# A change to a kernel

A Trainium2 kernel in Tile. Each change is traced through the code before it is run; then its result is given, and at the end why.

## The inputs

From the reference program:

~~~python
D_MODEL = 1024
BATCH = 1
SEQ = 512
DEPTH = 2
HEAD_DIM = 64
CONV_CH = 256
CONV_K = 31
SC_CH = 256
SC_K = 3
SWA_Q_HEADS = 4
SWA_KV_HEADS = 2
WINDOW = 128
BLOCK = 128
FOX_HEADS = 4
N_BUCKETS = 32
MAX_DISTANCE = 128
D_FF = 2816
N_BRANCH = 4
EPS = 1e-6
NEG_INF = -1e30
SWA_COLS = (SWA_Q_HEADS + 2 * SWA_KV_HEADS) * HEAD_DIM
FOX_COLS = 3 * FOX_HEADS * HEAD_DIM + FOX_HEADS
_SIZES = (CONV_CH, CONV_CH,
          SC_CH, SC_CH, SC_CH,
          SWA_Q_HEADS * HEAD_DIM, SWA_KV_HEADS * HEAD_DIM, SWA_KV_HEADS * HEAD_DIM,
          FOX_HEADS * HEAD_DIM, FOX_HEADS * HEAD_DIM, FOX_HEADS * HEAD_DIM, FOX_HEADS,
          N_BRANCH * D_MODEL)
SPLITS = tuple(int(s) for s in np.cumsum(_SIZES)[:-1])
IN_COLS = int(sum(_SIZES))
kernel_name = "hybrid_gated_conformer_shortconv_swa_fox"
_drawn_inputs = setup_inputs
def setup_inputs(seed: int = 0) -> dict:
    key = jax.random.key(seed)
    ks = jax.random.split(key, 32)
    L, D = DEPTH, D_MODEL
    return {
        "x": _normal(ks[0], (BATCH, SEQ, D), 1.0),
        "rel_bias": _normal(ks[1], (N_BUCKETS, SWA_Q_HEADS), 0.5),
        "ffn1_norm": 1.0 + _normal(ks[2], (L, D), 0.05),
        "ffn1_w_gate": _normal(ks[3], (L, D, D_FF), D ** -0.5),
        "ffn1_w_up": _normal(ks[4], (L, D, D_FF), D ** -0.5),
        "ffn1_w_down": _normal(ks[5], (L, D_FF, D), D_FF ** -0.5),
        "mix_norm": 1.0 + _normal(ks[6], (L, D), 0.05),
        "w_in": _normal(ks[7], (L, D, IN_COLS), D ** -0.5),
        "b_forget": 3.0 + _normal(ks[8], (L, FOX_HEADS), 0.5),
        "conf_dw": _normal(ks[9], (L, CONV_K, CONV_CH), CONV_K ** -0.5),
        "conf_dw_b": _normal(ks[10], (L, CONV_CH), 0.02),
        "conf_ln_g": 1.0 + _normal(ks[11], (L, CONV_CH), 0.05),
        "conf_ln_b": _normal(ks[12], (L, CONV_CH), 0.02),
        "conf_w_out": _normal(ks[13], (L, CONV_CH, D), CONV_CH ** -0.5),
        "sc_conv": _normal(ks[14], (L, SC_K, SC_CH), SC_K ** -0.5),
        "sc_w_out": _normal(ks[15], (L, SC_CH, D), SC_CH ** -0.5),
        "swa_q_norm": 1.0 + _normal(ks[16], (L, HEAD_DIM), 0.05),
        "swa_k_norm": 1.0 + _normal(ks[17], (L, HEAD_DIM), 0.05),
        "swa_sink": _normal(ks[18], (L, SWA_Q_HEADS), 0.5),
        "swa_w_o": _normal(ks[19], (L, SWA_Q_HEADS * HEAD_DIM, D), (SWA_Q_HEADS * HEAD_DIM) ** -0.5),
        "fox_q_norm": 1.0 + _normal(ks[20], (L, HEAD_DIM), 0.05),
        "fox_k_norm": 1.0 + _normal(ks[21], (L, HEAD_DIM), 0.05),
        "fox_w_o": _normal(ks[22], (L, FOX_HEADS * HEAD_DIM, D), (FOX_HEADS * HEAD_DIM) ** -0.5),
        "w_out": _normal(ks[23], (L, D, D), D ** -0.5),
        "ffn2_norm": 1.0 + _normal(ks[24], (L, D), 0.05),
        "ffn2_w_gate": _normal(ks[25], (L, D, D_FF), D ** -0.5),
        "ffn2_w_up": _normal(ks[26], (L, D, D_FF), D ** -0.5),
        "ffn2_w_down": _normal(ks[27], (L, D_FF, D), D_FF ** -0.5),
    }
def setup_inputs(seed=0):
    import zlib
    import numpy as np
    out = dict(_drawn_inputs(seed))
    spreads = {}
    factors = {'conf_dw_b': 3.4,
     'conf_ln_b': 7.088,
     'swa_q_norm': 8.0,
     'swa_k_norm': 8.0,
     'swa_sink': 29.626,
     'fox_q_norm': 6.609,
     'fox_k_norm': 5.872}
    for name, (base, spread) in spreads.items():
        noise = np.random.default_rng([zlib.crc32(name.encode()), seed]).standard_normal(out[name].shape)
        drawn = base * np.exp(spread * noise) if base else spread * noise
        out[name] = __import__('jax').numpy.asarray(drawn.astype(out[name].dtype))
    for name, factor in factors.items():
        out[name] = (out[name] * factor).astype(out[name].dtype)
    return out
~~~

## The kernel

This version passes the check below. Parts that the changes do not touch are left out, as marked.

~~~python
from collections import deque
from contextlib import ExitStack
import numpy as np
import concourse.bass as bass
from concourse import mybir
F32 = mybir.dt.float32
F32R = mybir.dt.float32r
BF16 = mybir.dt.bfloat16
I32 = mybir.dt.int32
AF = mybir.ActivationFunctionType
ALU = mybir.AluOpType
AX = mybir.AxisListType
P = 128
S = 512
NB = 4
D = 1024
# ... lines 17 to 23 stand in the diff
O_DW = 24
O_DWB = O_DW + 62
O_LNG = O_DWB + 2
O_LNB = O_LNG + 2
O_SC = O_LNB + 2
O_AQ = O_SC + 6
O_AK, O_FQ, O_FK = O_AQ + 1, O_AQ + 2, O_AQ + 3
O_SK = O_AK + 3
O_BF = O_SK + 4
NPAR = O_BF + 4
C_ONE = 0
C_ID = 128
# ... lines 36 to 38 left out
C_OH = 641
C_NEG = C_OH + 384
NCST = C_NEG + 384
SWA_PAIRS = ((0, 2), (1, 3))
NMM = 4
ZORDER = ("ca0", "cb0", "ca1", "cb1", "sc0", "A", "sx0", "sb0", "V", "sc1", "F", "sx1", "sb1")
GROUPS = {"A": 384, "V": 388, "F": 512}
NMM = 4
def _trunk(tc, xin, wst, wa, wv, wf, par, relb, cst, out):
    nc = tc.nc
    ctx = ExitStack()
    odd = ctx.enter_context(tc.tile_pool(name="odd", bufs=1))
# ... lines 51 to 60 stand in the diff
    def PSB():
        uid[0] += 1
        return psp.tile([P, S], F32, tag="bg", bufs=8 - NMM, name=f"bg_{uid[0]}")
    def TP():
        return T([P, S], F32, "tp", 4)
    def SP():
        return T([P, S], F32, "sp", 3)
# ... lines 68 to 74 stand in the diff
    def step(g):
        try:
            next(g)
            return True
        except StopIteration:
            return False
    def spawn(g):
        if step(g):
            active.append(g)
    def tick(start=0, nsmall=0):
        active[:] = [g for g in list(active) if step(g)]
        for _ in range(start):
            if waiting:
                spawn(waiting.popleft())
        for _ in range(nsmall):
            if small:
                small.popleft()()
    V, A = nc.vector, nc.scalar
    mm = nc.tensor.matmul
    unit = [None]
    after_unit = mybir.DependencyInfo(mybir.DependencyClass.Sync, mybir.DependencyReason.DATA)
    def stt(o, i0, s, i1, a, b):
        return V.scalar_tensor_tensor(out=o, in0=i0, scalar=s, in1=i1, op0=a, op1=b)
    def ts(o, i0, s1, s2, a, b=None):
        if b is None:
            V.tensor_scalar(out=o, in0=i0, scalar1=s1, scalar2=None, op0=a)
        else:
            V.tensor_scalar(out=o, in0=i0, scalar1=s1, scalar2=s2, op0=a, op1=b)
    x = [T([P, S], F32, f"x{k}") for k in range(KD)]
    pt_ = T([P, 2 * NPAR], F32, "par")
    ct = T([P, C_OH], F32, "cst")
    nc.sync.dma_start(pt_, par)
    ones = ct[:, C_ONE:C_ONE + P]
    one = ct[:, C_1:C_1 + 1]
    ident = ct[:, C_ID:C_ID + P]
    tri = ct[:, C_TRI:C_TRI + 2 * P]
    def pc(l, o, n=1):
# ... lines 112 to 151 stand in the diff
            for i in range(2):
                nc.sync.dma_start(ts_[i][0][:, sl], wst[i, :, sl])
            for k in (1, 2, 3) if h == 0 else (4, 5, 6, 7):
                nc.sync.dma_start(x[k], xin[:, k, :])
        nc.sync.dma_start(ct, cst[:, 0:C_OH])
        norm_split(st, 0)
        for h in range(2):
            sl = slice(512 * h, 512 * h + 512)
            for t in ts_:
# ... lines 161 to 172 stand in the diff
        mm(ps, lhsT=w[0], rhs=xx[0], start=first, stop=False)
        mm(ps, lhsT=w[0], rhs=xx[1], start=False, stop=False)
        unit[0] = mm(ps, lhsT=w[1], rhs=xx[0], start=False, stop=last)
    def split(o_hi, o_lo, src):
        A.copy(o_hi, src)
        V.tensor_sub(o_lo, src, f(o_hi))
    def rsq(v, n):
        r, t = SM(n), SM(n)
        ri = r.bitcast(I32)
        ts(ri, v.bitcast(I32), 1, None, ALU.logical_shift_right)
        ts(ri, ri, -1, 0x5F3759DF, ALU.mult, ALU.add)
        for _ in range(3):
            stt(t, r, -0.5, r, ALU.mult, ALU.mult)
            V.tensor_mul(t, t, v)
            stt(r, t, 1.5, r, ALU.add, ALU.mult)
        return r
    def row_factor(src, scale, eps, res):
        ps = PSB()
        for j in range(NB):
            mm(ps[:, j:j + 1], lhsT=src[:, j * P:(j + 1) * P], rhs=one, start=True, stop=True)
        v = SM(NB)
        ts(v, ps[:, 0:NB], scale, eps, ALU.mult, ALU.add)
        r = rsq(v, NB)
        yield
        ps = PSB()
        for j in range(NB):
            nc.tensor.transpose(ps[:, j * P:(j + 1) * P], r[:, j:j + 1].to_broadcast([P, P]), ident)
        A.copy(res, ps)
    class Norm:
        pass
    def norm_begin(l, off):
        st = Norm()
# ... lines 205 to 214 stand in the diff
        norm_sq(st, k)
    def norm_sq(st, k):
        if st.ss is None:
            st.ss = LT(24, F32)
            A.activation(st.ss, x[k], AF.Square)
        else:
            sq = TP()
            A.activation(sq, x[k], AF.Square)
            V.tensor_add(st.ss, st.ss, sq)
    def norm_end(st):
        st.rb = LT(28, F32)
        yield
        yield from row_factor(st.ss, 1.0 / D, EPS, st.rb)
    def renorm(st):
# ... lines 229 to 236 stand in the diff
    def proj(st, w, ps):
        for k in range(KD):
            mm3(ps, (w[0][:, k, :], w[1][:, k, :]), st.x[k], k == 0, k == KD - 1)
    def proj2(st, wa, pa, wb, pb):
        for k in range(KD):
            for w, ps in ((wa, pa), (wb, pb)):
                mm3(ps, (w[0][:, k, :], w[1][:, k, :]), st.x[k], k == 0, k == KD - 1)
            if k in (4, 6):
                tick()
    def down(hs, mg, nk, after):
        pss = [PSM() for _ in range(4)]
        for kc in range(nk):
            w = kt(nextw(), S)
            for c in range(4):
                for kk in range(2):
                    mm3(pss[c], (w[0][:, kk, c * P:(c + 1) * P], w[1][:, kk, c * P:(c + 1) * P]),
                        hs[2 * kc + kk], kc == 0 and kk == 0, kc == nk - 1 and kk == 1)
# ... lines 254 to 284 stand in the diff
                    norm_split(nxt, d)
                if last and fin is not None:
                    fin(d)
            for mg in range(2):
# ... lines 289 to 294 stand in the diff
    def setup():
        V.tensor_copy(idb, ident)
        V.tensor_copy(cmb, ct[:, C_CM:C_CM + P])
        rt = T([32, 4], F32, "rt")
        nc.gpsimd.dma_start(rt, relb)
        oh = TP()
        nc.gpsimd.dma_start(oh[0:32, 0:384], cst[0:32, C_OH:C_OH + 384])
        ng = TP()
        nc.gpsimd.dma_start(ng[0:4, 0:384], cst[0:4, C_NEG:C_NEG + 384])
        yield
        yield
        ps = PSB()
        mm(ps[0:4, 0:384], lhsT=rt, rhs=oh[0:32, 0:384], start=True, stop=True)
        br = TP()
        V.tensor_add(br[0:4, 0:384], ps[0:4, 0:384], ng[0:4, 0:384])
        scr = tc.dram_tile([4, P * 385], F32, name="toep")
        dst = bass.AP(tensor=scr.tensor, offset=scr.offset, ap=[[P * 385, 4], [385, P], [1, 384]])
        nc.gpsimd.dma_start(dst, br[0:4, 0:384].rearrange("p (o c) -> p o c", o=1).to_broadcast([4, P, 384]))
# ... lines 313 to 325 stand in the diff
                    tc.add_manual_dep(i.ins, unit[0].ins.name, after_unit, reason="paced")
            return go
        def glu(c, pa, pb):
            sg, ca = TP(), TP()
            V.tensor_mul(ca, pa, st.rb)
            if c == 0:
                V.tensor_mul(sg, pb, st.rb)
# ... lines 333 to 339 stand in the diff
            small.extend(conv_tap(c, j) for j in range(31))
            if c == 1:
                small.append(lambda: spawn(layernorm()))
        confT = []
        def layernorm():
            q0, q1, r = SP(), SP(), SP()
            V.tensor_add(q0, cacc[0], cacc[1])
            yield
            ps = PSB()
            mm(ps, lhsT=ones, rhs=q0, start=True, stop=True)
            for c in range(2):
                stt(cacc[c], ps, -4.0, cacc[c], ALU.mult, ALU.add)
            A.activation(q0, cacc[0], AF.Square)
            A.activation(q1, cacc[1], AF.Square)
# ... lines 354 to 356 left out
            for c in range(2):
                y, sg = TP(), TP()
                V.tensor_mul(y, cacc[c], r)
                ts(y, y, pc(l, O_LNG + c), pc(l, O_LNB + c), ALU.mult, ALU.add)
                A.activation(sg, y, AF.Sigmoid)
                V.tensor_mul(y, y, sg)
                hi, lo = LT(20 + 2 * c), LT(21 + 2 * c)
                split(hi, lo, y)
                confT.append((hi, lo))
                yield
        def qk_rsq(pv, nq, n):
            v = T([P, NB, n], F32, f"v{n}")
            for j in range(NB):
                sq = TP()
                A.activation(sq[:, 0:64 * n], pv[j][:, 0:64 * n], AF.Square)
                V.tensor_reduce(v[:, j, :], sq[:, 0:64 * n].rearrange("p (h c) -> p h c", c=64), AX.X, ALU.add)
            ts(v[:, :, 0:nq], v[:, :, 0:nq], 1.0, 64 * EPS, ALU.mult, ALU.add)
            ts(v[:, :, nq:n], v[:, :, nq:n], 1.0 / 64, EPS, ALU.mult, ALU.add)
            r = rsq(v.rearrange("p j h -> p (j h)"), NB * n)
            return r.rearrange("p (j h o) -> p j h o", j=NB, o=1)
        def qk_put(ps, g, hi, lo, done):
            A.activation(hi, ps, AF.Identity, scale=g)
            stt(lo, ps, g, f(hi), ALU.mult, ALU.subtract)
            done.append((hi, lo))
        cum = {}
        def forget():
            z = fl.rearrange("p j h -> p (j h)")
            ab, e, w, t = SM(16), SM(16), SM(16), SM(16)
            ts(ab, z, -1.0, None, ALU.mult)
            V.tensor_tensor(out=ab, in0=ab, in1=z, op=ALU.min)
            A.activation(e, ab, AF.Exp)
            ts(w, e, 1.0, None, ALU.add)
            A.activation(t, w, AF.Ln)
            stt(e, w, -1.0, e, ALU.add, ALU.subtract)
# ... lines 391 to 393 left out
            stt(t, z, 0.0, t, ALU.min, ALU.subtract)
            cq, ck = T([P, NB, 4, 2], F32, "cq"), T([P, NB, 4, 2], F32, "ck")
# ... lines 396 to 400 left out
            ps = PSB()
            mm(ps[:, 0:16], lhsT=tri[:, 0:P], rhs=t, start=True, stop=False)
            for j in range(1, NB):
                mm(ps[:, 4 * j:16], lhsT=tri[:, P:2 * P], rhs=t[:, 0:16 - 4 * j], start=False, stop=j == NB - 1)
            c = ps[:, 0:16].rearrange("p (j h o) -> p j h o", j=NB, o=1)
            V.tensor_copy(cq[:, :, :, 0:1], c)
            ts(ck[:, :, :, 1:2], c, -1.0, None, ALU.mult)
            cum["q"], cum["k"] = cq, ck
        fo = [(None, None), (None, None)]
        ptile = {}
        def fox_unit(h, i):
                W = (i + 1) * P
                N = max(W, 256)
                qs_ = slice(i * P, (i + 1) * P)
                ps = PSB()
                (qh, ql), (kh, kl) = qf[h], qf[4 + h]
                mm(ps[:, 0:N], lhsT=qh[:, qs_], rhs=kh[:, 0:N], start=True, stop=False)
                mm(ps[:, qs_], lhsT=idb, rhs=cmb, start=False, stop=False)
                mm(ps[:, 0:N], lhsT=qh[:, qs_], rhs=kl[:, 0:N], start=False, stop=False)
                mm(ps[:, 0:N], lhsT=ql[:, qs_], rhs=kh[:, 0:N], start=False, stop=True)
                nm, sm = SM(1), SM(1)
                V.tensor_reduce(nm, ps[:, 0:W], AX.X, ALU.max, negate=True)
                p = SP()
                A.activation(p[:, 0:W], ps[:, 0:W], AF.Exp, bias=nm, accum_out=sm)
                V.reciprocal(sm, sm)
# ... lines 426 to 433 stand in the diff
                for j in range(i + 1):
                    nc.tensor.transpose(pT[:, j * P:(j + 1) * P], p[:, j * P:(j + 1) * P], ident)
                split(ptile["h"][:, i, 0:i + 1, :].rearrange("p j c -> p (j c)"),
                      ptile["l"][:, i, 0:i + 1, :].rearrange("p j c -> p (j c)"), pT[:, 0:W])
        def fox_out(h):
                yield
                t, r = h // 2, slice(64 * (h % 2), 64 * (h % 2) + 64)
                if h % 2 == 0:
                    fo[t] = (LT(16 + 2 * t), LT(17 + 2 * t))
                ps = PSB()
                for j in range(NB):
                    q0 = min(j, 2)
                    v0, v1 = (z[:, j, P + t * P:P + (t + 1) * P] for z in (vh, vl))
                    p0, p1 = ptile["h"][:, q0:, j, :], ptile["l"][:, q0:, j, :]
                    o = ps[:, q0 * P:]
                    mm(o, lhsT=v0, rhs=p0, start=j == 0, stop=False)
                    mm(o, lhsT=v0, rhs=p1, start=False, stop=False)
                    mm(o, lhsT=v1, rhs=p0, start=False, stop=j == NB - 1)
                split(fo[t][0][r, :], fo[t][1][r, :], ps[r, :])
        qa = []
        so = [(None, None), (None, None)]
        stile = {}
        nsk = SM(4)
        ts(nsk, pc(l, O_SK, 4), -1.0, None, ALU.mult)
        def swa_unit(pr, n):
                W = P if n == 0 else 256
                nb = W // P
                qs_ = slice(n * P, (n + 1) * P)
                c0 = max(n - 1, 0) * P
                (qh, ql), (kh, kl) = qa[pr], qa[2]
                s = SP().rearrange("p (h k) -> p h k", h=2)
                for hf in range(2):
                    r = slice(64 * hf, 64 * hf + 64)
                    ps = PSB()
                    mm3(ps[:, 0:256], (qh[r, qs_], ql[r, qs_]), (kh[r, c0:c0 + 256], kl[r, c0:c0 + 256]),
                        True, True)
                    V.tensor_add(s[:, hf, 0:W], ps[:, 0:W], bias[:, 2 * pr + hf, 256 - W:256])
                mx, es, sm = SM(2), SM(2), SM(2)
                V.tensor_reduce(mx, s[:, :, 0:W], AX.X, ALU.max, negate=True)
                V.tensor_tensor(out=mx, in0=mx, in1=nsk[:, 2 * pr:2 * pr + 2], op=ALU.min)
                for hf in range(2):
                    h1 = slice(hf, hf + 1)
                    A.activation(es[:, h1], pc(l, O_SK + 2 * pr + hf), AF.Exp, bias=mx[:, h1])
                    A.activation(s[:, hf, 0:W], s[:, hf, 0:W], AF.Exp, bias=mx[:, h1], accum_out=sm[:, h1])
                V.tensor_add(sm, sm, es)
                V.reciprocal(sm, sm)
                for hf in range(2):
                    A.activation(s[:, hf, 0:W], s[:, hf, 0:W], AF.Identity, scale=sm[:, hf:hf + 1])
# ... lines 482 to 489 stand in the diff
                for hf in range(2):
                    for b in range(nb):
                        nc.tensor.transpose(pT[:, hf * W + b * P:hf * W + (b + 1) * P],
                                            s[:, hf, b * P:(b + 1) * P], ident)
                sl = (slice(0, 1), slice(1, 3), slice(3, 5), slice(5, 8, 2))[n]
                split(stile["h"][:, :, sl, :], stile["l"][:, :, sl, :],
                      pT[:, 0:2 * W].rearrange("p (h b c) -> p h b c", h=2, b=nb))
        def swa_out(pr):
                yield
                yield
                so[pr] = (LT(26 + 2 * pr), LT(27 + 2 * pr))
                for hf in range(2):
                    r = slice(64 * hf, 64 * hf + 64)
                    ps = PSB()
                    for n_, j in enumerate((0, 2, 1, 3)):
                        q0 = min(j, 2) * P
                        v0, v1 = vh[:, j, 0:P], vl[:, j, 0:P]
                        p0 = stile["h"][:, hf, 2 * j:2 * j + 2, :]
                        p1 = stile["l"][:, hf, 2 * j:2 * j + 2, :]
                        o = ps[:, q0:q0 + 256]
                        mm(o, lhsT=v0, rhs=p0, start=n_ == 0, stop=False, skip_group_check=True)
                        mm(o, lhsT=v0, rhs=p1, start=False, stop=False, skip_group_check=True)
                        mm(o, lhsT=v1, rhs=p0, start=False, stop=n_ >= 2, skip_group_check=True)
                    split(so[pr][0][r, :], so[pr][1][r, :], ps[r, :])
# ... lines 514 to 520 stand in the diff
            pv = [PSM() for _ in range(NB)]
            for kc in range(4):
                w = kt(nextw(), n)
                for j in range(NB):
                    sl = slice(j * P, (j + 1) * P)
                    for kk in range(2):
                        xh, xl = st.x[2 * kc + kk]
                        mm3(pv[j][:, 0:n], (xh[:, sl], xl[:, sl]), (w[0][:, kk, :], w[1][:, kk, :]),
                            kc == 0 and kk == 0, kc == 3 and kk == 1)
                if kc < 3:
                    tick(1, 1)
            if z == "V":
                for j in range(NB):
                    split(vh[:, j, :], vl[:, j, :], pv[j][:, 0:384])
                    V.tensor_add(fl[:, j, :], pv[j][:, 384:388], pc(l, O_BF, 4))
                spawn(forget())
            elif z == "A":
# ... lines 538 to 540 left out
            tick(1, 1)
        def qk_a(pv):
            zs = [LT(4 + j, F32) for j in range(NB)]
            for j in range(NB):
                A.copy(zs[j][:, 0:384], pv[j][:, 0:384])
            r = qk_rsq(pv, 4, 6)
            for j in range(NB):
                z = zs[j][:, 0:384].rearrange("p (h c) -> p h c", c=64)
                V.tensor_mul(z, z, r[:, j].to_broadcast([P, 6, 64]))
            for _ in range(4):
                yield
            for t, o in enumerate((O_AQ, O_AQ, O_AK)):
                yield
                ps = PSB()
                for j in range(NB):
                    nc.tensor.transpose(ps[:, j * P:(j + 1) * P], zs[j][:, t * P:(t + 1) * P], ident)
                qk_put(ps, pc(l, o), LT(16 + 2 * t), LT(17 + 2 * t), qa)
            for pr in range(2):
                waiting.extend(swa_unit(pr, n) for n in range(NB))
                waiting.append(swa_out(pr))
        def qk_f(pv):
            zs = [[LT(j, F32)[:, 0:264].rearrange("p (h c) -> p h c", c=66),
                   LT(4 + j, F32)[:, 0:264].rearrange("p (h c) -> p h c", c=66)] for j in range(NB)]
            for j in range(NB):
                for s_ in range(2):
                    A.copy(zs[j][s_][:, :, 0:64], pv[j][:, 256 * s_:256 * s_ + 256].rearrange("p (h c) -> p h c", c=64))
            r = qk_rsq(pv, 4, 8)
            for j in range(NB):
# ... lines 569 to 571 left out
            for _ in range(4):
                yield
            for j in range(NB):
                V.tensor_copy(zs[j][0][:, :, 64:66], cum["q"][:, j])
                V.tensor_copy(zs[j][1][:, :, 64:66], cum["k"][:, j])
            for t in range(8):
                if t % 2 == 0:
                    yield
                ps = PSB()
                for j in range(NB):
                    nc.tensor.transpose(ps[0:66, j * P:(j + 1) * P], zs[j][t // 4][:, t % 4, :], ident)
                b = 8 + 2 * t if t < 4 else 22 + 2 * t
                qk_put(ps[0:66, :], pc(l, (O_FQ, O_FK)[t // 4])[0:66], LT(b)[0:66, :], LT(b + 1)[0:66, :], qf)
            for h in range(4):
                waiting.extend(fox_unit(h, i) for i in range(NB))
                waiting.append(fox_out(h))
        def evacuate(z, ps):
            c = int(z[-1])
            if z in ("ca0", "ca1"):
                zp[z] = ps
# ... lines 592 to 598 stand in the diff
            elif z in ("sx0", "sx1"):
                su = zp["su"]
                V.tensor_mul(su[:, 2:2 + S], su[:, 2:2 + S], ps)
            else:
                su, t = zp["su"], TP()
                A.activation(t, su[:, 0:S], AF.Identity, scale=pc(l, O_SC + 3 * c))
                for j in (1, 2):
                    stt(t, su[:, j:j + S], pc(l, O_SC + 3 * c + j), t, ALU.mult, ALU.add)
                V.tensor_mul(t, t, ps)
                hi, lo = LT(22 + 2 * c), LT(23 + 2 * c)
                split(hi, lo, t)
                scT.append((hi, lo))
        wa, wb = kt(nextw()), kt(nextw())
        pa, pb_ = PSM(), PSM()
# ... lines 613 to 615 left out
        for z in ZORDER[2:]:
            if z in GROUPS:
                group(z)
                continue
            w, ps = kt(nextw()), PSM()
# ... lines 621 to 624 left out
            tick(1, 1)
# ... lines 626 to 628 left out
        def branch(ops, kind, rates):
            for mg in range(2):
                wo = kt(nextw(), S)
                for c in range(4):
                    d = 4 * mg + c
                    w, pg, pp = kt(nextw()), PSM(), PSM()
                    proj(st, w, pg)
# ... lines 636 to 638 left out
                    sg = TP()
                    A.activation(sg, pg, AF.Tanh, scale=0.5)
                    if kind == 0:
                        mg_[d] = LT(d, F32)
                        stt(mg_[d], sg, 1.0, pp, ALU.add, ALU.mult)
                    else:
                        stt(sg, sg, 1.0, pp, ALU.add, ALU.mult)
                        V.tensor_add(mg_[d], mg_[d], sg)
                    if kind == 3:
                        hi, lo = LT(mslots[d]), LT(mslots[d] + 1)
                        split(hi, lo, mg_[d])
                        mT.append((hi, lo))
                    tick(*rates)
        branch(scT, 0, (2, 2))
        branch(so, 1, (2, 3))
        while waiting:
            tick(2)
        branch(fo, 2, (0, 4))
        while active:
            tick(0, 9)
        branch(confT, 3, (0, 0))
        def after(d, ps):
            stt(x[d], ps, 0.5, x[d], ALU.mult, ALU.add)
            norm_split(nxt, d)
# ... lines 663 to 668 stand in the diff
    ps = PSB()
    for _ in range(13):
        mm(ps, lhsT=warm[:, 0:P], rhs=warm, start=True, stop=True)
    st = norm_begin(0, O_N1)
    load_first()
    for l in range(2):
        sm_ = norm_begin(l, O_NM)
        ffn(st, sm_, first=l == 0)
        s2 = norm_begin(l, O_N2)
        mixer(l, sm_, s2)
        if l == 0:
            st = norm_begin(1, O_N1)
            ffn(s2, st)
        else:
            ffn(s2, None, lambda d: nc.sync.dma_start(out[:, d, :], x[d]))
    ctx.close()
def _buckets():
    d = np.arange(P)
    big = 16 + (np.log(np.maximum(d, 1).astype(np.float32) / np.float32(16))
                / np.float32(np.log(8.0)) * np.float32(16)).astype(np.int32)
    return np.where(d < 16, d, np.minimum(big, 31))
def _constants():
    c = np.zeros((P, NCST), np.float32)
    p = np.arange(P)
    c[:, C_ONE:C_ONE + P] = 1.0 / D
    c[:, C_ID:C_ID + P] = np.eye(P)
    c[:, C_TRI:C_TRI + P] = p[:, None] <= p[None]
    c[:, C_TRI + P:C_TRI + 2 * P] = 1.0
    c[:, C_CM:C_CM + P] = np.where(p[None] <= p[:, None], 0.0, NEG)
# ... lines 698 to 701 left out
        if 0 <= dist < P:
            c[b[dist], C_OH + e] = 1.0
        else:
            c[:, C_NEG + e] = NEG
    return c
def _tiles_k8(w):
    n = w.shape[1] // P
    return w.reshape(KD, P, n, P).transpose(2, 1, 0, 3).reshape(n, P, 1024)
def _tiles_k2(w):
    kc = w.shape[0] // 256
    return w.reshape(kc, 2, P, 2, S).transpose(3, 0, 2, 1, 4).reshape(2, kc, P, 1024)
# ... lines 713 to 723 stand in the diff
    rep = lambda a: np.broadcast_to(a[None], (P, a.shape[0]))
    col = lambda a: np.tile(a, 2)[:, None]
    one = lambda a: np.concatenate([a, np.ones_like(a)])[:, None]
    for l in range(2):
        w = i["w_in"][l]
        ffn(l, 1)
        sl = lambda a, n=P: np.arange(a, a + n)
        cols = {"V": np.concatenate([sl(1664), sl(2304, 256), sl(2560, 4)]), "F": sl(1792, 512),
                "A": np.concatenate([sl(1280 + 64 * h, 64) for p in SWA_PAIRS for h in p] + [sl(1536)])}
        for c in range(2):
            for z, o in (("ca", 0), ("cb", 256), ("sb", 512), ("sc", 768), ("sx", 1024)):
                cols[f"{z}{c}"] = sl(o + P * c)
        chunks.extend(_tiles_k8(w[:, np.concatenate([cols[z] for z in ZORDER if z not in GROUPS])]))
        for z, n in GROUPS.items():
            groups[z].append(w[:, cols[z]].reshape(4, 2, P, n).transpose(0, 2, 1, 3).reshape(4, P, 2 * n))
        gates = _tiles_k8(w[:, 2564:])
        so = i["swa_w_o"][l].reshape(4, 64, D)[[0, 2, 1, 3]].reshape(256, D)
        for b, wo in ((1, i["sc_w_out"][l]), (2, so), (3, i["fox_w_o"][l]), (0, i["conf_w_out"][l])):
            o = _tiles_k2(wo)
            for mg in range(2):
                chunks.append(o[mg, 0])
                chunks.extend(gates[b * 8 + 4 * mg:b * 8 + 4 * mg + 4])
        o = _tiles_k2(i["w_out"][l])
        for mg in range(2):
            chunks.extend(o[mg])
        ffn(l, 2)
        par += [i["ffn1_norm"][l].reshape(KD, P).T, i["mix_norm"][l].reshape(KD, P).T,
                i["ffn2_norm"][l].reshape(KD, P).T]
        par += [i["conf_dw"][l][:, c * P:(c + 1) * P].T for c in range(2)]
        par += [i[n][l].reshape(2, P).T for n in ("conf_dw_b", "conf_ln_g", "conf_ln_b")]
        par += [i["sc_conv"][l][:, c * P:(c + 1) * P].T for c in range(2)]
# ... lines 755 to 757 left out
    return {
        "xin": i["x"][0].T.reshape(KD, P, S).transpose(1, 0, 2),
        "wst": np.stack(chunks),
        "wa": np.concatenate(groups["A"]),
        "wv": np.concatenate(groups["V"]),
        "wf": np.concatenate(groups["F"]),
        "par": np.concatenate(par, axis=1),
# ... lines 765 to 767 left out
def kernel(**inputs):
# ... lines 769 to 774 left out
    for name, a in _arrays({k: np.asarray(v) for k, v in inputs.items()}).items():
        a = np.ascontiguousarray(a)
        arrays[name] = a
        args.append(nc.dram_tensor(name, a.shape, mybir.dt.from_np(a.dtype), kind="ExternalInput").ap())
    args.append(nc.dram_tensor("out", (P, KD, S), F32, kind="ExternalOutput").ap())
# ... lines 780 to 783 left out
    return np.ascontiguousarray(got.transpose(1, 0, 2).reshape(D, S).T)[None]
~~~

## The check

Each version is built for the chip and then run in the instruction-level simulator with its race detector on. The run must end, and the outputs must be finite and agree with the reference within bounds. A version can fail by a data race, a semaphore race, a deadlock, NaN or inf, wrong values, a read of memory that it has not written, or a refusal by the build. The simulator fills memory that was never written with NaN and refuses most reads of bytes that still belong to an earlier tile. Tile gives a tile its slot at its first write; tiles of one tag take their slots in the order in which the code first writes them, while other ready work may be reordered; a deadlock over slots is found when the kernel is built. The race detector takes semaphore waits and drains, with what follows from them, as order. Queue order serves between TensorE's matmuls and transposes, except in the row-tile case below; on another engine it does not order a compute instruction's write after an earlier compute instruction's read, whatever the distance. It also counts as data races, when nothing orders them, two engines on one PSUM bank and 32-partition quadrant, reads included; two matmuls from different row tiles of one tiling mode into one bank and quadrant; and two Pool instructions in which different Q7 cores both read or both write the same 16 partitions, the cores being counted from each operand's start partition. A wait on an engine's compute instruction covers its earlier compute instructions. Most reads of SBUF or PSUM bytes last written under another tensor's name are refused, padding included.

## Change 1, to the kernel above

~~~diff
--- before.py
+++ after.py
@@ -17,7 +17,9 @@
 KD = 8
 FF = 2816
 NF = 22
-HALVES = ((0, 12), (12, 22))
+SEGS = ((0, 8), (8, 16), (16, 22))
+NSTD = 4
+B11, B21, B22, T1, T3, T2, T4 = range(0, 1792, 256)
 EPS = 1e-6
 NEG = -1e30
 O_N1, O_NM, O_N2 = 0, 8, 16
@@ -51,10 +53,18 @@
     sb = ctx.enter_context(tc.tile_pool(name="sb", bufs=1))
     psp = ctx.enter_context(tc.tile_pool(name="ps", bufs=1, space=bass.MemoryType.PSUM))
     uid = [0]
-    def T(shape, dt, tag, bufs=1):
+    stage = {}
+    def T(shape, dt, tag, bufs=1, pool=None):
         uid[0] += 1
         n = int(np.prod(shape[1:])) * (2 if dt == BF16 else 4)
-        return (odd if n % 2048 else sb).tile(shape, dt, tag=tag, bufs=bufs, name=f"{tag}_{uid[0]}")
+        pool = stage[pool] if pool else odd if n % 2048 else sb
+        return pool.tile(shape, dt, tag=tag, bufs=bufs, name=f"{tag}_{uid[0]}")
+    def open_stage(*names):
+        cx = ExitStack()
+        for n in names:
+            uid[0] += 1
+            stage[n] = cx.enter_context(tc.tile_pool(name=f"{n}{uid[0]}", bufs=1))
+        return cx
     def PSM():
         uid[0] += 1
         return psp.tile([P, S], F32, tag="mm", bufs=NMM, name=f"mm_{uid[0]}")
@@ -68,7 +78,7 @@
     def SM(n):
         return T([P, n], F32, f"sm{n}", 6)
     def LT(i, dt=F32R):
-        return T([P, S], dt, f"L{i}")
+        return T([P, S], dt, f"L{i}", pool=None if i in (24, 28) else "mix")
     def f(ap):
         return ap.bitcast(F32)
     active, waiting, small = [], deque(), deque()
@@ -112,40 +122,125 @@
         return pt_[:, l * NPAR + o:l * NPAR + o + n]
     wg = {"A": wa, "V": wv, "F": wf}
     nchunk = wst.shape[0]
-    sched = []
+    RW, RX = ("ws0", "ws1"), tuple(f"X{i}" for i in range(5))
+    HW, HE = ("h0", "h1", "h2"), ("h3", "h4")
+    items = []
     ci = 0
-    per_ffn = 2 * NF + 2 * (NF // 2)
+    def item(kind, n, srcs, q=False, raw=RW, a1=None, turn=0):
+        items.append((kind, n, srcs, raw, HW + HE if q else HW, a1 or (4 if q else 2), 3 if q else 2, turn))
+    def chunk(kind="w", k=1, **kw):
+        nonlocal ci
+        item(kind, 1024, [wst[ci + i] for i in range(k)], **kw)
+        ci += k
+    def ffn_items():
+        for _ in range(2 * NSTD):
+            chunk()
+        f0, nq, q = len(items), (NF - NSTD) // 2, 0
+        both = RW + RX
+        chunk("A11", q=True)
+        for t0, t1 in SEGS:
+            for t in range(max(t0, NSTD), t1, 2):
+                kw = dict(q=True, raw=both, turn=f0)
+                if q:
+                    chunk("A12", **kw)
+                else:
+                    chunk("A12", q=True)
+                chunk("S2", 2, a1=None if q else 2, **kw)
+                item("S3", 1024, [], **kw)
+                item("S1", 1024, [], **kw)
+                q += 1
+                if q < nq:
+                    chunk("A11", **kw)
+                item("S4", 1024, [], **kw)
+                item("A22", 1024, [], **kw)
+            for _ in range(2 * ((t1 - t0) // 2)):
+                if t1 < NF:
+                    chunk(**kw)
+                else:
+                    chunk()
     for l in range(2):
-        stream = ["w"] * per_ffn
+        ffn_items()
+        kc = {z: 4 * l for z in GROUPS}
         for z in ZORDER:
-            stream += [z] * 4 if z in GROUPS else ["w"]
-        stream += ["w"] * (4 * (2 + 8) + 8 + per_ffn)
-        kc = {z: 4 * l for z in GROUPS}
-        for z in stream:
-            if z == "w":
-                sched.append((1024, wst[ci]))
-                ci += 1
+            if z in GROUPS:
+                for _ in range(4):
+                    item("w", 2 * GROUPS[z], [wg[z][kc[z]]])
+                    kc[z] += 1
             else:
-                sched.append((2 * GROUPS[z], wg[z][kc[z]]))
-                kc[z] += 1
+                chunk()
+        for _ in range(4 * (2 + 8) + 8):
+            chunk()
+        ffn_items()
     assert ci == nchunk
-    loaded = deque()
-    pos = [0]
-    AHEAD = 2
-    def load_one():
-        n, src = sched[pos[0]]
-        pos[0] += 1
-        st = T([P, 1024], F32, "ws", 2)[:, 0:n]
-        wh = T([P, 1024], F32R, "wh", 3)[:, 0:n]
-        wl = T([P, 1024], F32R, "wl", 3)[:, 0:n]
-        nc.sync.dma_start(st, src)
-        split(wh, wl, st)
-        loaded.append((wh, wl))
+    used, seq = {}, [0]
+    def place(names):
+        n = min(names, key=lambda m: used.get(m, 0))
+        seq[0] += 1
+        used[n] = seq[0]
+        return n
+    raws, heads, ready = {}, {}, {}
+    pr, p1, p2, turn = [0], [0], [0], [0]
+    blk = {}
+    def load_raw(i):
+        kind, n, srcs, raw = items[i][:4]
+        raws[i] = []
+        for src in srcs:
+            t = T([P, 1024], F32, place(raw))[:, 0:n]
+            nc.sync.dma_start(t, src)
+            raws[i].append(t)
+        pr[0] = i + 1
+    def make_head(i):
+        kind, n, _, _, pl = items[i][:5]
+        while pr[0] <= i:
+            load_raw(pr[0])
+        r = raws.pop(i)
+        if kind == "S2":
+            blk["A21"], blk["A22"] = r
+            s1, s2 = T([P, 1024], F32, "X5"), T([P, 1024], F32, "X6")
+            V.tensor_add(s1, *r)
+            V.tensor_add(s2, s1, blk["A11"])
+            blk["S1"], blk["S2"], src = s1, s2, s2
+        elif kind == "S3":
+            src = T([P, 1024], F32, "X7")
+            V.tensor_add(src, blk["A11"], blk["A21"])
+        elif kind == "S4":
+            src = blk["S2"]
+            V.tensor_add(src, src, blk["A12"])
+        elif r:
+            blk[kind] = src = r[0]
+        else:
+            src = blk[kind]
+        pn = place(pl)
+        hi = T([P, 1024], F32R, "h" + pn, pool="ffn" if pn in HE else None)[:, 0:n]
+        A.copy(hi, src)
+        heads[i] = (src, hi, pn)
+        p1[0] = i + 1
+    def make_rest(i):
+        src, hi, pn = heads.pop(i)
+        lo = T([P, 1024], F32R, "l" + pn, pool="ffn" if pn in HE else None)[:, 0:items[i][1]]
+        V.tensor_sub(lo, src, f(hi))
+        ready[i] = (hi, lo)
+        p2[0] = i + 1
+    def nextw():
+        n = turn[0]
+        while True:
+            i, j = p1[0], p2[0]
+            if i < len(items) and i <= n + items[i][5] and i - j < 2:
+                make_head(i)
+                while pr[0] < len(items) and pr[0] <= i + 3 and items[pr[0]][7] and items[pr[0]][7] <= n:
+                    load_raw(pr[0])
+            elif j < i and j <= n + items[j][6]:
+                make_rest(j)
+            else:
+                break
+        turn[0] += 1
+        return ready.pop(n)
     def load_first():
         ts_ = []
         for i in range(2):
-            pos[0] += 1
-            ts_.append((T([P, 1024], F32, "ws", 2), T([P, 1024], F32R, "wh", 3), T([P, 1024], F32R, "wl", 3)))
+            ts_.append((T([P, 1024], F32, place(RW)), T([P, 1024], F32R, "hh%d" % i), T([P, 1024], F32R, "lh%d" % i)))
+            place(HW)
+            pr[0] = p1[0] = p2[0] = i + 1
         nc.sync.dma_start(x[0], xin[:, 0, :])
         for h in range(2):
             sl = slice(512 * h, 512 * h + 512)
@@ -161,12 +256,9 @@
                 split(t[1][:, sl], t[2][:, sl], t[0][:, sl])
             for k in (1, 2, 3) if h == 0 else (4, 5, 6, 7):
                 norm_split(st, k)
-        loaded.extend(t[1:] for t in ts_)
+        for i in range(2):
+            ready[i] = ts_[i][1:]
         spawn(norm_end(st))
-    def nextw():
-        while len(loaded) <= AHEAD and pos[0] < len(sched):
-            load_one()
-        return loaded.popleft()
     def kt(w, c=P):
         return [t.rearrange("p (k c) -> p k c", c=c) for t in w]
     def mm3(ps, w, xx, first, last):
@@ -205,10 +297,13 @@
         st.l, st.off, st.x = l, off, []
         st.ss = None
         return st
+    def xpair(st, k):
+        if k % 2 == 0:
+            st.pair = [T([P, 2 * S], F32R, f"X{k + i}") for i in range(2)]
+        return [t[:, S * (k % 2):S * (k % 2) + S] for t in st.pair]
     def norm_split(st, k):
         g = pc(st.l, st.off + k)
-        hi = T([P, S], F32R, f"xh{k}")
-        lo = T([P, S], F32R, f"xl{k}")
+        hi, lo = xpair(st, k)
         A.activation(hi, x[k], AF.Identity, scale=g)
         stt(lo, x[k], g, f(hi), ALU.mult, ALU.subtract)
         st.x.append((hi, lo))
@@ -229,8 +324,7 @@
         st.x = []
         for k in range(KD):
             y = TP()
-            hi = T([P, S], F32R, f"xh{k}")
-            lo = T([P, S], F32R, f"xl{k}")
+            hi, lo = xpair(st, k)
             stt(y, x[k], pc(st.l, st.off + k), st.rb, ALU.mult, ALU.mult)
             split(hi, lo, y)
             st.x.append((hi, lo))
@@ -254,31 +348,108 @@
                 if kc == nk - 1:
                     after(4 * mg + c, pss[c])
     def ffn(st, nxt, fin=None, first=False):
-        for hi_, (t0, t1) in enumerate(HALVES):
-            hs = []
-            def hidden(t, pg, pu, rb):
-                sg, us = TP(), TP()
-                V.tensor_mul(sg, pg, rb)
-                A.activation(sg, sg, AF.Silu)
-                V.tensor_mul(us, pu, rb)
-                V.tensor_mul(us, us, sg)
-                i = 2 * (t - t0)
-                h, hl = LT(i), LT(i + 1)
-                split(h, hl, us)
-                hs.append((h, hl))
-            for t in range(t0, t1):
+        cx = open_stage("ffn", "tf")
+        T([P, 16], F32, "off", pool="tf")
+        th = [T([P, 1792], F32R, f"th{k}", pool="tf") for k in range(4)]
+        tl = [T([P, 1792], F32R, f"tl{k}", pool="tf") for k in range(4)]
+        def halves(k):
+            y = T([P, 2 * S], F32, "cc", 2, pool="ffn")
+            ta, tb = SP(), SP()
+            for i in range(2):
+                stt(y[:, S * i:S * i + S], x[k + 4 * i], pc(st.l, st.off + k + 4 * i), st.rb, ALU.mult, ALU.mult)
+            b = [y[:, 256 * i:256 * i + 256] for i in range(4)]
+            split(th[k][:, B11:B11 + 256], tl[k][:, B11:B11 + 256], b[0])
+            V.tensor_sub(ta[:, 0:256], b[0], b[1])
+            V.tensor_sub(ta[:, 256:S], b[1], b[3])
+            A.copy(th[k][:, B21:B21 + S], y[:, S:2 * S])
+            A.copy(th[k][:, T1:T1 + S], ta)
+            stt(tb[:, 0:256], ta[:, 0:256], -1.0, b[3], ALU.mult, ALU.subtract)
+            V.tensor_add(tb[:, 256:S], b[2], tb[:, 0:256])
+            A.copy(th[k][:, T2:T2 + S], tb)
+            for o, src in ((B21, y[:, S:2 * S]), (T1, ta), (T2, tb)):
+                V.tensor_sub(tl[k][:, o:o + S], src, f(th[k][:, o:o + S]))
+        def product(ps, w, o, first=False):
+            for s in range(2):
+                for k in range(4):
+                    c = slice(256 * k + P * s, 256 * k + P * s + P)
+                    d, t0, t1 = ps[:, 256 * s:256 * s + 256], th[k][:, o:o + 256], tl[k][:, o:o + 256]
+                    mm(d, lhsT=w[0][:, c], rhs=t0, start=first and s == 0 and k == 0, stop=False,
+                       skip_group_check=True)
+                    mm(d, lhsT=w[0][:, c], rhs=t1, start=False, stop=False, skip_group_check=True)
+                    mm(d, lhsT=w[1][:, c], rhs=t0, start=False, stop=s == 1 and k == 3, skip_group_check=True)
+        def gu(t):
+            return t.rearrange("p (s c) -> p s c", s=2)
+        def begin():
+            w, a, c11 = nextw(), PSB(), SP()
+            product(a, w, B11, True)
+            A.copy(c11, a)
+            return a, c11
+        nxtq = [None]
+        hs = []
+        def put(us):
+            i = 2 * len(hs)
+            h, hl = (T([P, S], F32R, f"hs{j}", pool="ffn") for j in (i, i + 1))
+            split(h, hl, us)
+            hs.append((h, hl))
+        def hidden(pg, pu, rb):
+            sg, us = TP(), TP()
+            V.tensor_mul(sg, pg, rb)
+            A.activation(sg, sg, AF.Silu)
+            V.tensor_mul(us, pu, rb)
+            V.tensor_mul(us, us, sg)
+            put(us)
+        def quad(t):
+            a, c11 = nxtq[0] or begin()
+            w, b = nextw(), PSM()
+            product(b, w, B21, True)
+            V.tensor_add(c11, c11, b)
+            w = nextw()
+            product(a, w, T2)
+            cc = T([P, 2 * S], F32, "cc", 2, pool="ffn").rearrange("p (s h c) -> p s h c", s=2, h=2)
+            A.copy(cc[:, :, 0, :], gu(a))
+            w, c = nextw(), PSM()
+            product(c, w, T3, True)
+            w = nextw()
+            product(a, w, T1)
+            A.copy(cc[:, :, 1, :], gu(a))
+            V.tensor_sub(cc[:, :, 1, :], gu(c), cc[:, :, 1, :])
+            nxtq[0] = begin() if t + 2 < NF else None
+            w = nextw()
+            product(a, w, B22)
+            sg = TP()
+            A.activation(sg[:, 0:256], c11[:, 0:256], AF.Silu)
+            A.activation(sg[:, 256:S], a[:, 0:256], AF.Silu)
+            V.tensor_mul(sg[:, 0:256], sg[:, 0:256], c11[:, 256:S])
+            V.tensor_mul(sg[:, 256:S], sg[:, 256:S], a[:, 256:S])
+            put(sg)
+            w = nextw()
+            product(c, w, T4)
+            V.tensor_sub(cc[:, :, 0, :], gu(c), cc[:, :, 0, :])
+            sg = TP()
+            A.activation(sg, cc[:, 0].rearrange("p h c -> p (h c)"), AF.Silu)
+            V.tensor_mul(sg, sg, cc[:, 1].rearrange("p h c -> p (h c)"))
+            put(sg)
+        for t0, t1 in SEGS:
+            hs.clear()
+            for t in range(t0, min(NSTD, t1)):
                 wg, wu = kt(nextw()), kt(nextw())
                 pg, pu = PSM(), PSM()
                 if t < 1:
                     proj2(st, wg, pg, wu, pu)
                 else:
+                    halves(t)
                     proj(st, wg, pg)
                     proj(st, wu, pu)
                 if first and t == 0:
                     spawn(setup())
-                hidden(t, pg, pu, st.rb)
+                if t == 0:
+                    halves(0)
+                hidden(pg, pu, st.rb)
                 tick()
-            last = hi_ == 1
+            for t in range(max(NSTD, t0), t1, 2):
+                quad(t)
+                tick()
+            last = t1 == NF
             def after(d, ps):
                 stt(x[d], ps, 0.5, x[d], ALU.mult, ALU.add)
                 if last and nxt is not None:
@@ -289,6 +460,7 @@
                 down(hs, mg, (t1 - t0) // 2, after)
             if last and nxt is not None:
                 spawn(norm_end(nxt))
+        cx.close()
     idb = T([P, P], BF16, "idb")
     cmb = T([P, P], BF16, "cmb")
     bias = T([P, 4, 256], F32, "bias")
@@ -313,13 +485,14 @@
         src = bass.AP(tensor=scr.tensor, offset=scr.offset + 127, ap=[[384, P], [P * 385, 4], [1, 256]])
         nc.gpsimd.dma_start(bias, src)
     def mixer(l, st, nxt):
+        cx = open_stage("mix", "modd")
         cacc = [None, None]
         uu = [None, None]
         def conv_tap(c, j):
             def go():
                 w, src = pc(l, O_DW + c * 31 + j), uu[c][:, j:j + S]
                 if j == 0:
-                    cacc[c] = T([P, S], F32, f"cacc{c}")
+                    cacc[c] = T([P, S], F32, f"cacc{c}", pool="mix")
                     A.activation(cacc[c], src, AF.Identity, bias=pc(l, O_DWB + c), scale=w)
                 else:
                     i = stt(cacc[c], src, w, cacc[c], ALU.mult, ALU.add)
@@ -333,7 +506,7 @@
                 A.activation(sg, sg, AF.Sigmoid)
             else:
                 A.activation(sg, pb, AF.Sigmoid)
-            u = T([P, 30 + S], F32, f"u{c}")
+            u = T([P, 30 + S], F32, f"u{c}", pool="modd")
             uu[c] = u
             V.memset(u[:, 0:30], 0.0)
             V.tensor_mul(u[:, 30:30 + S], ca, sg)
@@ -426,8 +599,8 @@
                 A.activation(p[:, 0:W], p[:, 0:W], AF.Identity, scale=sm)
                 yield
                 if i == 0:
-                    ptile["h"] = T([P, 2048], F32R, "pth").rearrange("p (q j c) -> p q j c", q=4, j=4)
-                    ptile["l"] = T([P, 2048], F32R, "ptl").rearrange("p (q j c) -> p q j c", q=4, j=4)
+                    ptile["h"] = T([P, 2048], F32R, "pth", pool="mix").rearrange("p (q j c) -> p q j c", q=4, j=4)
+                    ptile["l"] = T([P, 2048], F32R, "ptl", pool="mix").rearrange("p (q j c) -> p q j c", q=4, j=4)
                     V.memset(f(ptile["h"][:, 2, 3, :]), 0.0)
                     V.memset(f(ptile["l"][:, 2, 3, :]), 0.0)
                 pT = PSB()
@@ -482,8 +655,8 @@
                 yield
                 yield
                 if n == 0:
-                    stile["h"] = T([P, 2048], F32R, "pth").rearrange("p (h s c) -> p h s c", h=2, s=8)
-                    stile["l"] = T([P, 2048], F32R, "ptl").rearrange("p (h s c) -> p h s c", h=2, s=8)
+                    stile["h"] = T([P, 2048], F32R, "pth", pool="mix").rearrange("p (h s c) -> p h s c", h=2, s=8)
+                    stile["l"] = T([P, 2048], F32R, "ptl", pool="mix").rearrange("p (h s c) -> p h s c", h=2, s=8)
                     V.memset(f(stile["h"][:, :, 6, :]), 0.0)
                     V.memset(f(stile["l"][:, :, 6, :]), 0.0)
                 pT = PSB()
@@ -514,7 +687,7 @@
         zp = {}
         qf = []
         scT = []
-        vh, vl = T([P, NB, 384], F32R, "vh"), T([P, NB, 384], F32R, "vl")
+        vh, vl = (T([P, NB, 384], F32R, n, pool="mix") for n in ("vh", "vl"))
         fl = T([P, NB, 4], F32, "fl")
         def group(z):
             n = GROUPS[z]
@@ -592,7 +765,7 @@
             elif z in ("cb0", "cb1"):
                 glu(c, zp[f"ca{c}"], ps)
             elif z in ("sc0", "sc1"):
-                su = T([P, 2 + S], F32, "su")
+                su = T([P, 2 + S], F32, "su", pool="modd")
                 zp["su"] = su
                 V.memset(su[:, 0:2], 0.0)
                 A.copy(su[:, 2:2 + S], ps)
@@ -663,6 +836,7 @@
         for mg in range(2):
             down(mT, mg, 4, after)
         spawn(norm_end(nxt))
+        cx.close()
     warm = T([P, 2 * S], BF16, "sp", 3)[:, 0:S]
     V.memset(warm, 0.0)
     A.activation(SM(1), warm[:, 0:1], AF.Silu)
@@ -713,11 +887,20 @@
 def _arrays(i):
     chunks, groups = [], {z: [] for z in GROUPS}
     def ffn(l, n):
-        g, u = _tiles_k8(i[f"ffn{n}_w_gate"][l]), _tiles_k8(i[f"ffn{n}_w_up"][l])
+        wg, wu = i[f"ffn{n}_w_gate"][l], i[f"ffn{n}_w_up"][l]
+        g, u = _tiles_k8(wg), _tiles_k8(wu)
         d = _tiles_k2(i[f"ffn{n}_w_down"][l])
-        for t0, t1 in HALVES:
-            for t in range(t0, t1):
-                chunks.extend([g[t], u[t]])
+        def block(k, t):
+            b = np.stack([w[512 * k:512 * k + 512, P * t:P * t + P].reshape(4, P, P) for w in (wg, wu)])
+            return b.transpose(2, 1, 0, 3).reshape(P, 1024)
+        for t in range(NSTD):
+            chunks.extend([g[t], u[t]])
+        chunks.append(block(0, NSTD))
+        for t0, t1 in SEGS:
+            for t in range(max(t0, NSTD), t1, 2):
+                chunks.extend([block(1, t), block(0, t + 1), block(1, t + 1)])
+                if t + 2 < NF:
+                    chunks.append(block(0, t + 2))
             for mg in range(2):
                 chunks.extend(d[mg, t0 // 2:t1 // 2])
     par = []
~~~

### Trace

1. Hunks in order.
- Constants: `HALVES` becomes `SEGS`; column offsets B11=0, B21=256, B22=512, T1=768, T3=1024, T2=1280, T4=1536.
- Pools: `T` gains `pool`; `open_stage` opens "ffn"/"tf" or "mix"/"modd". `LT` goes to "mix" except L24 and L28.
- Loader: items with kinds, raw slots ws0, ws1, X0..X4, sums in X5..X7, heads in hh/lh slots 0..4.
- `load_first`: tags hh0, hh1, lh0, lh1.
- `xpair`: normalised x in X0..X7, two [P,512] halves per tile.
- `ffn`: `halves`, `product`, `quad`; PSUM tags bg and mm.
- Mixer: cacc, u, su, pth, ptl, vh, vl move to stage pools.
- Host: `block` and the new chunk order.

2. Algebra. `halves` stores B11, B21, B22, T1=B11-B12, T3=B12-B22, T2=B12-B11-B22, T4=B21+T2. The loader forms S1=A21+A22, S2=S1+A11, S3=A11+A21, S4=S2+A12. Are the plus signs wrong for a Winograd scheme?
- a = A11·B11 + S2·T2, saved in cc0; c = S3·T3.
- Then a += S1·T1, and cc1 = c - a. The B11 terms are -A11 (from A11·B11), +(S1+A11) from -S2·T2, and -S1 from -S1·T1, with A11+A21 times T3 giving no B11. The sum is 0, as C22 needs. The B12 terms are (A11+A21) - (S1+A11) + S1 = A21, correct. The B22 terms are -(A11+A21) + S1 + A11 = A22, correct.
- After S4·B22, a has B22 terms -S2 + S2 + A12 = A12 and B12 terms S2 - S1 = A11; B11 gives A11 - S2 + S1 = 0. That is C12.
- cc0 = c + A22·T4 - saved: B11 gives -A22 - A11 + S2 = A21; B21 gives A22; B12 gives S3 + A22 - S2 = 0; B22 gives -S3 - A22 + S2 = 0. That is C21.
- c11 = A11·B11 + A12·B21. All four agree.

3. Order of weights. `quad` takes A12, S2, S3, S1, next A11, S4, A22, and the items list the same. Host: block(0,4), then block(1,t), block(0,t+1), block(1,t+1), block(0,t+2); items consume one, one, two, one. For t=20, q reaches 9=nq and no A11 is added; the host tests `t + 2 < NF`. Down chunks number 8, 8, 6 on both sides. `block` yields (p, k, s, col), and `product` reads at 256*k+128*s.

4. PSUM. `start` is true only at s=0, k=0. The PSUM page says this clears the bits of the whole bank, so the s=1 columns overwrite first and then add. Later products with start=False add over set bits in both halves. Mid-group reads are followed by later adds, ordered by Tile's tracked dependencies. Each Vector instruction has one PSUM input: `tensor_add(c11, c11, b)`, `tensor_sub(.., gu(c), ..)`, `tensor_mul(.., a[..])`. The carried `a` holds one of four bg banks across the downs, leaving three to background work. mm: b and c end before `down` takes four.

5. Layout. cc[:, 0] is gate and cc[:, 1] up, each (h c)=512 tokens. c11 columns 0:256 gate and 256:512 up; `a` the same. `put` gives t then t+1, matching hs order. rb is already inside `halves`; x is read there at t=0..3, before the first down changes x. All 1792 columns of th and tl are written. th, tl and heads are written as F32R.

6. X slots against st.x. Could a raw load in X0 cut off standard projections? The first S2 has a1=2 and index f0+2, so its head is made at turn f0, after all eight standard weights are used and their matmuls emitted. Prefetch needs turn f0 too. The last downs use raw RW, so `norm_split(nxt, d)` finds X without raw users to come.

7. Raw lifetimes. Inside a segment a quad makes four loads over seven slots. A12 is load 0 and its slot returns at load 7, the second next A11, after S4 was made. At a segment end A11 for t=8 is load 0, then eight downs follow: d1..d6 take the other six slots and d7 takes A11's slot. Yet S2 and S3 of t=8 still read `blk["A11"]`, later in the code.
- Does this close a cycle? d7's DMA waits for the release of A11, that is for `tensor_add(s2, s1, blk["A11"])` and the S3 add.
- Those need A21 and A22. After d8 (slot of d1) and A12 (slot of d2), A21 takes d3's slot and A22 d4's. Both are free after the heads and rests of d3 and d4, which need only earlier matmuls.
- X5, X6, X7 are free once the previous quad's rests ran. Neither add needs an h slot, a PSUM bank or a d7 matmul.
So there is no cycle: the loads and adds are ready work that can be moved ahead of d7, and the release rule protects A11's bytes. The same holds at t=16. It costs a stall and rests on reordering.

8. In-place S4. `tensor_add(src, src, blk["A12"])` changes S2's tile; S2's rest comes earlier, because `i - j < 2` limits heads without rests. A22 and S1 heads read unchanged tiles.

9. Head slots. q items look 4 ahead over five names, so n..n+4 fill all five and no later one is taken. Others look 2 ahead over three. At the change from A22 to a last down, two earlier items at most are live, and the least used of h0..h2 is not among them. h3 and h4 are first used at turn f0-4 or later, within the open stage; the last q item ends before `cx.close()`.

10. Space. Persistent large tiles: x 16384, ws 8192, X 32768, h/l 24576, tp 8192, sp 6144, L24 and L28 4096, making 100352. Small ones are about 10950. FFN stage: h3/h4 16384, cc 8192, hs 32768, tf 57408, making 114752. The sum is about 226050 bytes. The earlier version held L0..L37 77824, weights 32768, x and xh/xl 49152, tp/sp 14336, pth/ptl 16384, vh/vl 12288, cacc 4096, u/su 6392 and 10950 small, about 224190, and built. So the 208 KiB figure does not bind here; the new total is below 229376, about 3 KiB short. Mixer stage: 224190 again. The exact limit does not stand in the lines.

11. norm_end pending over a close uses L24, L28, SM and PSB, outside the stages. Mixer generators are drained by `while active`. SP: c11 of two quads fits in three. The "off" tile is never read.

12. Weighing. The algebra, order, banks and slots agree. The riskiest access is S2's and S3's late read of `blk["A11"]` after d7 has claimed its tag; A21 and A22 landing in d3's and d4's slots closes it. The thin space margin remains second. The forecast is that the version passes, with a slot deadlock or a space refusal as the alternatives.

Verdict before the run: it passes the check (chance of passing: 66 in 100).

### Result

The version was refused by the build.

~~~text
ValueError: Not enough space for pool "tf41" with 56.0625 kb per partition, max_allocated=0 in MemoryType.SB. There was 55.125 kb per partition left
  Pool allocated at kernel.py:66
  line 964, in kernel: _trunk(tc, *args)
  line 858, in _trunk: ctx.close()
~~~

## Trying a fix

Pool "tf41" is the first `ffn` stage's "tf". It asks for 56.0625 KiB: `off` is 64 bytes and eight `[P, 1792]` F32R tiles of `th` and `tl` are 57344. Only 55.125 KiB remain after the persistent pools and "ffn", so 960 bytes are missing. The `open_stage("ffn", "tf")` line, with its tiles, sets this off. Meanwhile `odd` holds mixer-only tiles through both FFN stages: six slots each of sm16, sm24 and sm32 are 384 + 576 + 768 = 1728 bytes, and `fl` adds 64. A repair must free at least 960 bytes during the FFN without shrinking its operands. Giving these 1792 bytes the mixer's lifetime does so, keeps every buffer count, and leaves the mixer's total essentially unchanged. `SM(4)` and smaller stay persistent, because `row_factor` uses `SM(NB)` across stages.

~~~diff
--- before.py
+++ after.py
@@ -77,5 +77,5 @@
         return T([P, S], F32, "sp", 3)
     def SM(n):
-        return T([P, n], F32, f"sm{n}", 6)
+        return T([P, n], F32, f"sm{n}", 6, "modd" if n > 4 else None)
     def LT(i, dt=F32R):
         return T([P, S], dt, f"L{i}", pool=None if i in (24, 28) else "mix")
@@ -689,5 +689,5 @@
         scT = []
         vh, vl = (T([P, NB, 384], F32R, n, pool="mix") for n in ("vh", "vl"))
-        fl = T([P, NB, 4], F32, "fl")
+        fl = T([P, NB, 4], F32, "fl", pool="modd")
         def group(z):
             n = GROUPS[z]
~~~

The FFN gains 1792 bytes against 960 missing, leaving 832. The mixer needs about 112900 bytes of stage space before the move, against 113792 available; both sides grow by 1792, so it should fit with under 1 KiB left. The printed users of `forget` and `qk_rsq` finish before `cx.close()`. The main remaining risk is a slot deadlock that the space refusal hid, around the late reads of `blk["A11"]`; passing is somewhat likelier than not. Chance of passing: 66 in 100.

The patched version deadlocked.

~~~text
DeadlockException: Deadlock detected!
Tile ws1_774_4859 (needed by I-4860, InstDMACopy from kernel.py::189) is waiting for a slot of tag 'ws1' of pool 'sb' (bufs=1); all of that tag's slots are held by ws1_746_4707.
Tile hh2_747_4709 (needed by I-4710, InstTensorCopy from kernel.py::215) is waiting for a slot of tag 'hh2' of pool 'sb' (bufs=1); all of that tag's slots are held by hh2_714_4540.
Tile ws0_808_5028 (needed by I-5029, InstDMACopy from kernel.py::189) is waiting for a slot of tag 'ws0' of pool 'sb' (bufs=1); all of that tag's slots are held by ws0_792_4960.
If the tiles on a line above must be live at the same time, raise bufs= for their tag or give some of them another tag.
  line 963, in kernel: with _tile.TileContext(nc) as tc:
~~~

### A second try, on top of the first

The space fault is gone; the deadlock it hid now shows. `branch` takes `wo` and keeps it over four later weights. The old tag "wh" with three slots let the next head take any free slot. Change 1's `place` fixes names by age, so `wo` in `h2` is followed by w1 in `h0`, w2 in `h1` and w3 again in `h2`, while `wo` still has matmuls to come. This matches `hh2_747` waiting on `hh2_714`: w3's head waits for `wo`. The remaining `wo` matmuls need "mm" banks, which are first written in code order behind w3's `pg`. The raw `ws1_746` cannot leave without that head, so `ws1_774` waits; `ws0_808` likely waits further down the chain. The repair must make slots h0 to h2 interchangeable again, for heads and rests, in `load_first` too.

~~~diff
--- before.py
+++ after.py
@@ -212,5 +212,6 @@
             src = blk[kind]
         pn = place(pl)
-        hi = T([P, 1024], F32R, "h" + pn, pool="ffn" if pn in HE else None)[:, 0:n]
+        e = pn in HE
+        hi = T([P, 1024], F32R, "h" + pn if e else "hh", 1 if e else 3, "ffn" if e else None)[:, 0:n]
         A.copy(hi, src)
         heads[i] = (src, hi, pn)
@@ -218,5 +219,6 @@
     def make_rest(i):
         src, hi, pn = heads.pop(i)
-        lo = T([P, 1024], F32R, "l" + pn, pool="ffn" if pn in HE else None)[:, 0:items[i][1]]
+        e = pn in HE
+        lo = T([P, 1024], F32R, "l" + pn if e else "lh", 1 if e else 3, "ffn" if e else None)[:, 0:items[i][1]]
         V.tensor_sub(lo, src, f(hi))
         ready[i] = (hi, lo)
@@ -239,5 +241,5 @@
         ts_ = []
         for i in range(2):
-            ts_.append((T([P, 1024], F32, place(RW)), T([P, 1024], F32R, "hh%d" % i), T([P, 1024], F32R, "lh%d" % i)))
+            ts_.append((T([P, 1024], F32, place(RW)), T([P, 1024], F32R, "hh", 3), T([P, 1024], F32R, "lh", 3)))
             place(HW)
             pr[0] = p1[0] = p2[0] = i + 1
~~~

With `wo` holding one slot, w3 takes w1's after w1's matmuls, so the cycle opens as in the earlier version. In the quads `place` still sends two of five items to h3 and h4, and the other three rotate as before. The space total is unchanged at six 4096-byte tiles. Left as risks are a second deadlock deeper in the program, at the late `blk["A11"]` reads, and a numeric or race fault that no build has yet let through. Chance of passing: 70 in 100.

The patched version passed the check.

The pass confirms that both faults of the build are cured: the space shortage and the slot deadlock; the patched version was not run on a chip. "must make slots h0 to h2 interchangeable" is too strong, since keeping `wo`'s name out of `place` would also do. That `wo`'s matmuls fill `pp` rests on left-out lines. `fl` and the low-part hunk were not tested alone. The slots of `sm16`, `sm24`, `sm32` and `fl` no longer outlive their stage; the algebra stays.

## Why change 1 failed

Two rules decide the case. The persistent pools and the open stage pools must fit together. Before the change the total was about 224190 bytes, which built.

The second rule concerns slots. A tag with one buffer gives its slot up only after the last use of the tile in it, uses later in the code included. Choosing the oldest name assumes that weights are finished in the order in which they are taken. `wo = kt(nextw(), S)` stays in use while four `w` tiles come and go, so its name comes round again too early. A head that waits for `wo`, while `wo`'s later use waits behind that head's matmuls, closes a cycle. Before the change "wh" and "wl" had three buffers each, and a new tile could take any that was free, which protected `branch`.

On a chip. The build refuses this version, so no program exists and nothing reaches a chip.

The trace in hindsight. Step 10 went wrong. Its sum of "about 226050 bytes" was held against the full partition, "below 229376, about 3 KiB short". Nothing showed that all 229376 bytes are usable. The earlier total of 224190 shows that 208 KiB is not the builder's limit for this kernel either. The only proven bound was 224190, and the new total stood about 1860 above it.

Step 10 admitted that the exact limit is not in the lines, yet the forecast still counted on a margin that step 12 itself called thin. The small tiles stayed at "about 10950" without itemised bytes, although the whole shortage of 960 bytes could be met from them.

Step 9 counted head slots by distance ahead, "Others look 2 ahead over three", which holds if each weight is finished before its name returns. It did not look at `branch`, where `wo` outlives its turn. Step 12's claim that the slots agree falls with it.

The late read of `blk["A11"]`, which step 12 ranked as the riskiest access, stands unchanged in the patched version, so it was no fault under this check.

To carry over. When a change moves tiles into per-stage pools, sum the persistent tiles with each stage in bytes and compare the peak with the largest total known to build, not with the raw partition size; a larger total may still fit, but nothing has shown it yet. When one tag with several buffers becomes several tags with one each, look for a tile that outlives its turn in the rotation, at every caller, not only in the code that the change rewrites.
